# A change to a kernel

A Trainium2 kernel in Tile. Each change is traced through the code before it is run; then its result is given, and at the end why.

## The inputs

From the reference program:

~~~python
D_MODEL = 1024
BATCH = 1
SEQ = 512
DEPTH = 1
GRID_W = 64
CTX_LEN = 256
EPS = 1e-6
ROPE_THETA = 10000.0
V_HEAD_DIM = 128
QK_NOPE_DIM = 128
QK_ROPE_DIM = 64
Q_LORA_RANK = 256
KV_LORA_RANK = 256
MLA_HEADS = D_MODEL // (2 * V_HEAD_DIM)
MLA_WIDTH = MLA_HEADS * V_HEAD_DIM
QK_HEAD_DIM = QK_NOPE_DIM + QK_ROPE_DIM
Q_BLOCK = 128
HGRN_KEY_DIM = 128
HGRN_VAL_DIM = 128
HGRN_HEADS = D_MODEL // (2 * HGRN_VAL_DIM)
HGRN_WIDTH = HGRN_HEADS * HGRN_KEY_DIM
CHUNK = 64
MIX_WIDTH = MLA_WIDTH + HGRN_HEADS * HGRN_VAL_DIM
IN_SIZES = (Q_LORA_RANK, KV_LORA_RANK, QK_ROPE_DIM,
            HGRN_WIDTH, HGRN_WIDTH, HGRN_WIDTH, HGRN_WIDTH, HGRN_WIDTH)
IN_COLS = sum(IN_SIZES)
D_FF = -(-8 * D_MODEL // (3 * 256)) * 256
kernel_name = "hymba_mla_hgrn2_dit_block"
_drawn_inputs = setup_inputs
def setup_inputs(seed: int = 0) -> dict:
    key = jax.random.key(seed)
    ks = jax.random.split(key, 24)
    def nrm(k, shape, scale):
        return jax.random.normal(k, shape, jnp.float32) * scale
    def gain(k, shape):
        return 1.0 + nrm(k, shape, 0.05)
    return {
        "x": nrm(ks[0], (BATCH, SEQ, D_MODEL), 1.0),
        "c": nrm(ks[1], (BATCH, D_MODEL), 1.0),
        "ctx": nrm(ks[2], (BATCH, CTX_LEN, D_MODEL), 1.0),
        "c_ctx": nrm(ks[3], (D_MODEL,), 1.0),
        "w_mod": nrm(ks[4], (DEPTH, D_MODEL, 6 * D_MODEL), 0.5 * D_MODEL ** -0.5),
        "b_mod": nrm(ks[5], (DEPTH, 6 * D_MODEL), 0.02),
        "g_norm_mix": gain(ks[6], (DEPTH, D_MODEL)),
        "g_norm_ffn": gain(ks[7], (DEPTH, D_MODEL)),
        "w_in": nrm(ks[8], (DEPTH, D_MODEL, IN_COLS), D_MODEL ** -0.5),
        "g_q_norm": gain(ks[9], (DEPTH, Q_LORA_RANK)),
        "w_uq": nrm(ks[10], (DEPTH, Q_LORA_RANK, MLA_HEADS * QK_HEAD_DIM), Q_LORA_RANK ** -0.5),
        "g_kv_norm": gain(ks[11], (DEPTH, KV_LORA_RANK)),
        "w_ukv": nrm(ks[12], (DEPTH, KV_LORA_RANK, MLA_HEADS * (QK_NOPE_DIM + V_HEAD_DIM)), KV_LORA_RANK ** -0.5),
        "lb_fwd": nrm(ks[13], (DEPTH + 1, HGRN_WIDTH), 0.1),
        "lb_bwd": nrm(ks[14], (DEPTH + 1, HGRN_WIDTH), 0.1),
        "g_hgrn_norm": gain(ks[15], (DEPTH, HGRN_VAL_DIM)),
        "w_out": nrm(ks[16], (DEPTH, MIX_WIDTH, D_MODEL), MIX_WIDTH ** -0.5),
        "w_gate": nrm(ks[17], (DEPTH, D_MODEL, D_FF), D_MODEL ** -0.5),
        "w_up": nrm(ks[18], (DEPTH, D_MODEL, D_FF), D_MODEL ** -0.5),
        "w_down": nrm(ks[19], (DEPTH, D_FF, D_MODEL), D_FF ** -0.5),
        "g_final": gain(ks[20], (D_MODEL,)),
    }
def setup_inputs(seed=0):
    import zlib
    import numpy as np
    out = dict(_drawn_inputs(seed))
    spreads = {}
    factors = {'ctx': 5.502,
     'c_ctx': 2.919,
     'g_norm_mix': 3.839,
     'g_norm_ffn': 3.576,
     'g_q_norm': 8.0,
     'w_uq': 3.214,
     'g_kv_norm': 8.0,
     'lb_fwd': 7.306,
     'lb_bwd': 7.534,
     'g_hgrn_norm': 7.772}
    for name, (base, spread) in spreads.items():
        noise = np.random.default_rng([zlib.crc32(name.encode()), seed]).standard_normal(out[name].shape)
        drawn = base * np.exp(spread * noise) if base else spread * noise
        out[name] = __import__('jax').numpy.asarray(drawn.astype(out[name].dtype))
    for name, factor in factors.items():
        out[name] = (out[name] * factor).astype(out[name].dtype)
    return out
~~~

## The kernel

This version passes the check below.

~~~python
import math
from contextlib import ExitStack
import numpy as np
import concourse.bass as bass
import concourse.tile as tile
from concourse import mybir
from concourse._compat import with_exitstack
F32 = mybir.dt.float32
F32R = mybir.dt.float32r
I32 = mybir.dt.int32
AF = mybir.ActivationFunctionType
ALU = mybir.AluOpType
AX = mybir.AxisListType
P = 128
DM = 1024
KT = DM // P
NL = 512
NC = 256
NT = NL + NC
NH = 4
CH = 64
NCH = NL // CH
DFF = 2816
FT = DFF // P
EPS = 1e-6
SCALE = 1.0 / math.sqrt(192.0)
UNIT = 1024
NW_IN = 25
VC = {}
_off = 0
for _n, _w in (("c", 8), ("cc", 8), ("bmod", 48), ("gmix", 8), ("gffn", 8), ("gq", 2),
               ("gkv", 2), ("lb", 16), ("gon", 1), ("gfin", 8)):
    VC[_n] = (_off, _off + _w)
    _off += _w
NVEC = _off
CC = {}
_off = 0
for _n, _w in (("ident", 128), ("sel", 2), ("cos", 512), ("sin", 512)):
    CC[_n] = (_off, _off + _w)
    _off += _w
NCST = _off
@with_exitstack
def block_kernel(ctx: ExitStack, tc: tile.TileContext, xT, ctxT, vec, cin, cst, msk, rst, wm, wmt, wi, wqkv, wo, wgu, wd, out):
    nc = tc.nc
    def pool(name, side, bufs=1):
        return tc.alloc_tile_pool(name=name, bufs=bufs, side=side, reuse_waits="tile")
    psum = ctx.enter_context(tc.tile_pool(name="psum", bufs=4, space=bass.MemoryType.PSUM))
    uid = [0]
    def nm(s):
        uid[0] += 1
        return f"{s}_{uid[0]}"
    def big():
        return psum.tile([P, 2, 512], F32, tag="big", name=nm("big"), bufs=2)
    def sm():
        return psum.tile([P, 512], F32, tag="sm", name=nm("sm"), bufs=4)
    L0 = pool("L0", "left")
    cs = L0.tile([P, NCST], F32, name="cs")
    vc = L0.tile([P, NVEC], F32, name="vc")
    ones = L0.tile([P, P], F32, name="ones")
    epst = L0.tile([P, 1], F32, name="epst")
    nc.sync.dma_start(vc, vec)
    nc.vector.memset(ones, 1.0)
    nc.vector.memset(epst, EPS)
    epst2 = L0.tile([P, 1], F32, name="epst2")
    def V(name):
        a, b = VC[name]
        return vc[:, a:b]
    def C(name):
        a, b = CC[name]
        return cs[:, a:b]
    ident = C("ident")
    units = []
    for u in range(NW_IN):
        units.append(("wi", wi[u], UNIT))
    for u in range(4):
        units.append(("wqkv", wqkv[u], UNIT))
    for u in range(8):
        units.append(("wo", wo[u], UNIT))
    for u in range(2 * FT):
        units.append(("wgu", wgu[u], UNIT))
    for n in range(KT):
        for part in range(3):
            w = UNIT if part < 2 else DFF - 2 * UNIT
            units.append(("wd", wd[n][:, part * UNIT : part * UNIT + w], w))
    made = []
    stage = {"pool": L0, "f": 3, "s": 3}
    def make_unit(i):
        kind, src, w = units[i]
        f = L0.tile([P, UNIT], F32, tag="wf", name=nm("wf"), bufs=3)
        nc.sync.dma_start(f[:, :w], src)
        if kind == "wo" and i >= WO0 + 4:
            hi = stage["pool"].tile([P, UNIT], F32R, tag="rh", name=nm("rh"), bufs=4)
            lo = stage["pool"].tile([P, UNIT], F32R, tag="rl", name=nm("rl"), bufs=4)
        elif i == GU0 + 3:
            hi = N2.tile([P, UNIT], F32R, tag="xh", name=nm("xh"), bufs=1)
            lo = N2.tile([P, UNIT], F32R, tag="xl", name=nm("xl"), bufs=1)
        else:
            hi = L0.tile([P, UNIT], F32R, tag="wh", name=nm("wh"), bufs=3)
            lo = L0.tile([P, UNIT], F32R, tag="wl", name=nm("wl"), bufs=3)
        nc.scalar.copy(hi[:, :w], f[:, :w])
        nc.vector.tensor_sub(lo[:, :w], f[:, :w], hi[:, :w].bitcast(F32))
        made.append((hi, lo))
    WO0 = NW_IN + 4
    GU0 = WO0 + 8
    WD0 = GU0 + 2 * FT
    def prefetch(n):
        while len(made) < min(n, len(units)):
            make_unit(len(made))
    def unit(i, ahead=2):
        prefetch(i + 1 + ahead)
        return made[i]
    def mm3(o, L, R, start, stop):
        (lh, ll), (rh, rl) = L, R
        nc.tensor.matmul(o, lh, rh, start=start, stop=False, skip_group_check=True)
        nc.tensor.matmul(o, lh, rl, start=False, stop=False, skip_group_check=True)
        nc.tensor.matmul(o, ll, rh, start=False, stop=stop, skip_group_check=True)
    def sl(t, f):
        return f(t[0]), f(t[1])
    side = []
    def tick(n=1):
        for _ in range(n):
            for g in list(side[:3]):
                if next(g, 1):
                    side.remove(g)
    def drain():
        while side:
            tick()
    def rstd_sums(sqs, ntok):
        nb = ntok // P
        pss = sm()
        for b in range(nb):
            for j, s in enumerate(sqs):
                nc.tensor.matmul(pss[:, 2 * b : 2 * b + 2], s[:, b * P : (b + 1) * P], ones[:, 0:2],
                                 start=(j == 0), stop=(j == len(sqs) - 1), skip_group_check=True)
        return pss[:, 0 : 2 * nb : 2], nb
    def newton(r, t, v, n):
        for _ in range(n):
            nc.vector.tensor_mul(t, r, r)
            nc.vector.scalar_tensor_tensor(t, t, -0.5, v, op0=ALU.mult, op1=ALU.mult)
            nc.vector.scalar_tensor_tensor(r, t, 1.5, r, op0=ALU.add, op1=ALU.mult)
    def rstd_cols(tp, sums, dim, fast=False):
        src, n = sums
        v = tp.tile([P, 4], F32, tag="rs_v", name=nm("rsv"), bufs=2)[:, :n]
        t = tp.tile([P, 4], F32, tag="rs_t", name=nm("rst"), bufs=2)[:, :n]
        r = tp.tile([P, 4], F32, tag="rs_r", name=nm("rsr"), bufs=2)[:, :n]
        if fast:
            nc.scalar.activation(r, src, AF.Sqrt, bias=epst, scale=1.0 / dim)
            nc.vector.tensor_scalar(v, src, 1.0 / dim, EPS, op0=ALU.mult, op1=ALU.add)
            nc.vector.reciprocal(r, r)
            newton(r, t, v, 1)
        else:
            i = tp.tile([P, 4], I32, tag="rs_i", name=nm("rsi"), bufs=2)[:, :n]
            nc.vector.tensor_scalar(v, src, 1.0 / dim, EPS, op0=ALU.mult, op1=ALU.add)
            nc.vector.tensor_scalar(i, v.bitcast(I32), 1, None, op0=ALU.arith_shift_right)
            nc.vector.tensor_scalar(r.bitcast(I32), i, -1.0, float(0x5F3759DF), op0=ALU.mult, op1=ALU.add)
            newton(r, t, v, 3)
        return r, n
    def rstd_diag(tp, cols):
        r, nb = cols
        dg = tp.tile([P, 4, P], F32, tag="rs_d", name=nm("rsd"), bufs=1)
        for b in range(nb):
            if b % 2:
                nc.scalar.activation(dg[:, b, :], ident, AF.Copy, scale=r[:, b : b + 1])
            else:
                nc.vector.tensor_scalar(dg[:, b, :], ident, r[:, b : b + 1], None, op0=ALU.mult)
        return dg, nb
    def rstd_spread(diag):
        dg, nb = diag
        pb = sm()
        for b in range(nb):
            nc.tensor.matmul(pb[:, b * P : (b + 1) * P], ones, dg[:, b, :], start=True, stop=True,
                             skip_group_check=True)
        return pb
    def rstd_bcast(tp, sqs, ntok, dim, fast=False):
        return rstd_spread(rstd_diag(tp, rstd_cols(tp, rstd_sums(sqs, ntok), dim, fast)))
    D = pool("D", "right")
    onh = D.tile([P, NH, NL], F32R, name="onh")
    onl = D.tile([P, NH, NL], F32R, name="onl")
    shg = D.tile([P, NH, NL], F32, name="shg")
    scb = D.tile([P, DM], F32, name="scb")
    E = pool("E", "right")
    cqh = E.tile([P, 2, NL], F32R, name="cqh")
    cql = E.tile([P, 2, NL], F32R, name="cql")
    ckh = E.tile([P, 2, NT], F32R, name="ckh")
    ckl = E.tile([P, 2, NT], F32R, name="ckl")
    B = pool("B", "right")
    hh = B.tile([P, KT, NL], F32R, name="hh")
    hl = B.tile([P, KT, NL], F32R, name="hl")
    gh = B.tile([P, KT, NC], F32R, name="gh")
    gl = B.tile([P, KT, NC], F32R, name="gl")
    A = pool("A", "right")
    xs = A.tile([P, KT, NL], F32, name="xs")
    xc = A.tile([P, KT, NC], F32, name="xc")
    csil = L0.tile([P, KT, 32], F32, name="csil")
    nc.gpsimd.memset(csil, 0.0)
    ce = A.tile([P, 16], F32, name="ce")
    nc.sync.dma_start(cs[:, : CC["cos"][0]], cst[:, : CC["cos"][0]])
    for k in range(KT):
        nc.sync.dma_start(xs[:, k, :], xT[:, k, :])
    def load_wm(u):
        f = A.tile([P, UNIT], F32, tag="wm", name=nm("wm"), bufs=4)
        nc.sync.dma_start(f, wm[u])
        return f
    wms = [load_wm(0), load_wm(1)]
    for k in range(0, KT, 4):
        nc.sync.dma_start(xc[:, k : k + 4, :], ctxT[:, k : k + 4, :])
    prefetch(1)
    wms += [load_wm(2), load_wm(3)]
    nc.scalar.activation(ce, vc[:, 0:16], AF.Exp, scale=-1.0)
    nc.vector.tensor_scalar(ce, ce, 1.0, None, op0=ALU.add)
    nc.vector.reciprocal(ce, ce)
    nc.vector.tensor_mul(csil[:, :, 0:1], vc[:, 0:8].rearrange("p (k o) -> p k o", o=1),
                         ce[:, 0:8].rearrange("p (k o) -> p k o", o=1))
    nc.vector.tensor_mul(csil[:, :, 1:2], vc[:, 8:16].rearrange("p (k o) -> p k o", o=1),
                         ce[:, 8:16].rearrange("p (k o) -> p k o", o=1))
    lb = L0.tile([P, 8], F32, name="lb")
    oml = L0.tile([P, 8], F32, name="oml")
    noml = L0.tile([P, 8], F32, name="noml")
    lm = A.tile([P, 8], F32, name="lm")
    l0 = A.tile([P, 8], F32, name="l0")
    l1 = A.tile([P, 8], F32, name="l1")
    lbv = V("lb")
    nc.vector.tensor_max(lm, lbv[:, 0:8], lbv[:, 8:16])
    nc.vector.tensor_sub(l0, lbv[:, 0:8], lm)
    nc.vector.tensor_sub(l1, lbv[:, 8:16], lm)
    nc.scalar.activation(l0, l0, AF.Exp)
    nc.scalar.activation(l1, l1, AF.Exp)
    nc.vector.tensor_add(l1, l0, l1)
    nc.vector.reciprocal(l1, l1)
    nc.vector.tensor_mul(lb, l0, l1)
    nc.vector.tensor_scalar(oml, lb, -1.0, 1.0, op0=ALU.mult, op1=ALU.add)
    nc.vector.tensor_scalar(noml, lb, 1.0, None, op0=ALU.subtract)
    dummy = A.tile([P, 1], F32, name="dummy")
    nc.scalar.activation(dummy, epst, AF.Sqrt)
    acl = A.tile([P, NL], F32, name="acl")
    acc = A.tile([P, NC], F32, name="acc")
    for k in range(KT):
        sq_ = A.tile([P, NL], F32, tag="t512", name=nm("sql"), bufs=2) if k else acl
        nc.scalar.activation(sq_, xs[:, k, :], AF.Square)
        if k:
            nc.vector.tensor_add(acl, acl, sq_)
    rl, rc = acl, acc
    def modvec(k):
        ps = sm()
        for j in range(2):
            f = wms[2 * k + j]
            for kk in range(4):
                g = kk
                nc.tensor.matmul(ps[32 * g : 32 * g + 32, :256], csil[:, 4 * j + kk, :], f[:, kk * 256 : (kk + 1) * 256],
                                 start=(j == 0), stop=(j == 1), skip_group_check=True, tile_position=(0, 32 * g))
            if 2 * k + j + 4 < 2 * KT:
                wms.append(load_wm(2 * k + j + 4))
        sb = A.tile([P, 256], F32, tag="modsb", name=nm("modsb"), bufs=2)
        nc.vector.tensor_copy(sb, ps[:, :256])
        return sb
    def modsel(k, sb):
        p2 = sm()
        for j in range(2):
            nc.tensor.matmul(p2[:, 2 * j : 2 * j + 2], sb[:, j * P : (j + 1) * P], C("sel"), start=True, stop=True,
                             skip_group_check=True)
        ab = A.tile([P, 4], F32, tag="ab", name=nm("ab"), bufs=3)
        nc.vector.tensor_scalar(ab[:, 0:2], p2[:, 0:2], bm[:, 8 + k : 9 + k], 1.0, op0=ALU.add, op1=ALU.add)
        nc.vector.tensor_scalar(ab[:, 0:2], ab[:, 0:2], V("gmix")[:, k : k + 1], None, op0=ALU.mult)
        nc.vector.tensor_scalar(ab[:, 2:4], p2[:, 2:4], bm[:, k : k + 1], None, op0=ALU.add)
        return ab
    def make_h(src, r, n, k, ab, j, oh, ol):
        t = A.tile([P, n], F32, tag=f"t{n}", name=nm("tl"), bufs=2)
        nc.vector.scalar_tensor_tensor(t, src[:, k, :], ab[:, j : j + 1], r, op0=ALU.mult, op1=ALU.mult)
        nc.scalar.activation(oh[:, k, :], t, AF.Identity, bias=ab[:, 2 + j : 3 + j])
        nc.vector.scalar_tensor_tensor(ol[:, k, :], t, ab[:, 2 + j : 3 + j], oh[:, k, :].bitcast(F32), op0=ALU.add,
                                       op1=ALU.subtract)
    bm = V("bmod")
    Cv = pool("Cv", "left")
    vt = Cv.tile([P, 6, 512], F32, name="vt")
    sb = modvec(0)
    pb = rstd_bcast(A, [acl], NL, DM, fast=True)
    ab = modsel(0, sb)
    make_h(xs, pb, NL, 0, ab, 0, hh, hl)
    nc.scalar.copy(rl, pb)
    for k in range(KT):
        sq_ = A.tile([P, NC], F32, tag="t256", name=nm("sqc"), bufs=2) if k else acc
        nc.scalar.activation(sq_, xc[:, k, :], AF.Square)
        if k:
            nc.vector.tensor_add(acc, acc, sq_)
    pb = rstd_bcast(A, [acc], NC, DM, fast=True)
    nc.scalar.copy(rc, pb[:, :NC])
    make_h(xc, rc, NC, 0, ab, 1, gh, gl)
    g0 = [big(), big()]
    g0c = [sm(), sm()]
    vacc = [g0[0][:, 0, :], g0[0][:, 1, :], g0[1][:, 0, :], g0[1][:, 1, :], g0c[0], g0c[1]]
    nxt = modvec(1)
    for k in range(KT):
        w = unit(k // 2, 1)
        if k + 1 < KT:
            abn = modsel(k + 1, nxt)
            make_h(xs, rl, NL, k + 1, abn, 0, hh, hl)
            make_h(xc, rc, NC, k + 1, abn, 1, gh, gl)
        R = sl(w, lambda t: t[:, (k % 2) * 512 : (k % 2) * 512 + 512])
        for tt in range(6):
            if tt < 4:
                L = (hh[:, k, tt * P : (tt + 1) * P], hl[:, k, tt * P : (tt + 1) * P])
            else:
                L = (gh[:, k, (tt - 4) * P : (tt - 3) * P], gl[:, k, (tt - 4) * P : (tt - 3) * P])
            mm3(vacc[tt], L, R, k == 0, k == KT - 1)
            if tt == 2 and k + 2 < KT:
                nxt = modvec(k + 2)
    for tt in range(6):
        if tt % 2:
            nc.scalar.copy(vt[:, tt, :], vacc[tt])
        else:
            nc.vector.tensor_copy(vt[:, tt, :], vacc[tt])
    A.release()
    mod = L0.tile([P, 4, 8], F32, name="mod")
    nc.sync.dma_start(scb, cin.rearrange("(o c) -> o c", o=1).to_broadcast([P, DM]))
    scs = shg.rearrange("p h t -> p (h t)")[:, :DM]
    nc.scalar.activation(scs, scb, AF.Sigmoid)
    nc.vector.tensor_mul(scb, scb, scs)
    scx = cs[:, CC["cos"][0] : CC["cos"][0] + DM]
    def late_mod(i):
        sc = scb if i < 24 else scx
        f = L0.tile([P, UNIT], F32, tag="wf", name=nm("wl"), bufs=3)
        nc.sync.dma_start(f, wmt[i])
        nc.vector.scalar_tensor_tensor(f, f, 1.0, sc, op0=ALU.mult, op1=ALU.mult,
                                       accum_out=mod[:, i // 8, i % 8 : i % 8 + 1])
        if i % 8 == 7:
            nc.vector.tensor_add(mod[:, i // 8, :], mod[:, i // 8, :], bm[:, 16 + i - 7 : 17 + i])
    HG = pool("HG", "left")
    mk = HG.tile([P, 2, P], I32, name="mk")
    reset = HG.tile([P, 528], F32, name="reset")
    nc.sync.dma_start(reset, rst)
    nc.sync.dma_start(mk, msk)
    nc.sync.dma_start(cs[:, CC["cos"][0] :], cst[:, CC["cos"][0] :])
    fx = []
    for j in range(2):
        t = HG.tile([P, NC + 2], F32, name=f"fx{j}")
        nc.gpsimd.memset(t, 1.0)
        fx.append(t)
    am = []
    for j in range(2):
        t = HG.tile([P, 4, P], F32, name=f"am{j}")
        nc.gpsimd.memset(t, 0.0)
        am.append(t)
    zc = HG.tile([P, NC], F32, name="zc")
    nc.gpsimd.memset(zc, 0.0)
    zr = HG.tile([P, P], F32R, name="zr")
    nc.gpsimd.memset(zr.bitcast(F32), 0.0)
    def project(u, lat=True, ctx_=True, ahead=2):
        w = unit(u, ahead)
        ps = big()
        for k in range(KT):
            L = sl(w, lambda t: t[:, k * P : (k + 1) * P])
            if lat:
                mm3(ps[:, 0, :], L, (hh[:, k, :], hl[:, k, :]), k == 0, k == KT - 1)
            if ctx_:
                mm3(ps[:, 1, :NC], L, (gh[:, k, :], gl[:, k, :]), k == 0, k == KT - 1)
            if k in ((2, 5) if ctx_ else (3,)):
                tick()
        return ps.rearrange("p a b -> p (a b)")
    HU = 4
    def gates(h, d):
        ps = project(HU + 4 * h + d)
        sg = HG.tile([P, NT], F32, tag="sg", name=nm("sg"), bufs=2)
        nc.scalar.activation(sg, ps[:, :NT], AF.Sigmoid)
        return sg
    def hgrn_q(h):
        ps = project(HU + 4 * h + 2, ctx_=False)
        q = HG.tile([P, NL], F32, tag="q", name=nm("q"), bufs=2)
        nc.scalar.copy(q, ps[:, :NL])
        return q
    dirs = {}
    done = {-1}
    def hgrn_dir(h, d, sg, q):
        while h - 1 not in done:
            yield
        col = d * 4 + h
        lbs, oms, nos = lb[:, col : col + 1], oml[:, col : col + 1], noml[:, col : col + 1]
        s3 = sg[:, :NL].rearrange("p (c t) -> p c t", t=CH)
        G = HG.tile([P, 2, NCH, 33], F32, tag="G", name=nm("G"), bufs=1)
        nc.scalar.activation(G[:, 0], s3[:, :, 32::-1], AF.Identity, scale=oms, bias=lbs)
        nc.scalar.activation(G[:, 1], s3[:, :, 31:64], AF.Identity, scale=oms, bias=lbs)
        fc = fx[d]
        nc.scalar.activation(fc[:, 1 : NC + 1], sg[:, NL:NT], AF.Identity, scale=oms, bias=lbs)
        kk = HG.tile([P, NT], F32, tag="kk", name=nm("kk"), bufs=2)
        nc.vector.tensor_scalar(kk, sg, 1.0, nos, op0=ALU.subtract, op1=ALU.mult)
        S = HG.tile([P, 2, NCH, 33], F32, tag="S", name=nm("S"), bufs=2)
        nc.vector.tensor_tensor_scan(S.rearrange("p a c t -> p (a c t)"), G.rearrange("p a c t -> p (a c t)"),
                                     reset, 1.0, op0=ALU.mult, op1=ALU.max)
        I = G
        nc.vector.reciprocal(I, S)
        W = HG.tile([P, NC], F32, tag="W", name=nm("W"), bufs=1)
        if d == 0:
            nc.vector.tensor_tensor_scan(W[:, ::-1], fc[:, 2 : NC + 2][:, ::-1], zc, 1.0, op0=ALU.mult, op1=ALU.max)
        else:
            nc.vector.tensor_tensor_scan(W, fc[:, 0:NC], zc, 1.0, op0=ALU.mult, op1=ALU.max)
        kc = kk[:, NL:NT]
        nc.vector.tensor_mul(kc, kc, W)
        yield
        pt2 = sm()
        cT = HG.tile([P, 2, P], F32, tag="cT", name=nm("cT"), bufs=1)
        for j in range(2):
            nc.tensor.transpose(pt2[:, j * P : (j + 1) * P], kk[:, NL + j * P : NL + (j + 1) * P], ident)
        nc.scalar.copy(cT.rearrange("p j t -> p (j t)"), pt2[:, : 2 * P])
        qt = HG.tile([P, NCH, CH], F32, tag="qt", name=nm("qt"), bufs=2)
        q3 = q.rearrange("p (c t) -> p c t", t=CH)
        k3 = kk[:, :NL].rearrange("p (c t) -> p c t", t=CH)
        if d == 0:
            nc.vector.tensor_mul(k3[:, :, 0:32], k3[:, :, 0:32], S[:, 0, :, 31::-1])
            nc.vector.tensor_mul(k3[:, :, 32:64], k3[:, :, 32:64], I[:, 1, :, 1:33])
            nc.vector.tensor_mul(qt[:, :, 0:32], q3[:, :, 0:32], I[:, 0, :, 31::-1])
            nc.vector.tensor_mul(qt[:, :, 32:64], q3[:, :, 32:64], S[:, 1, :, 1:33])
            eref, elast = S[:, 0, :, 32], S[:, 1, :, 32]
        else:
            nc.vector.tensor_mul(k3[:, :, 0:32], k3[:, :, 0:32], I[:, 0, :, 32:0:-1])
            nc.vector.tensor_mul(k3[:, :, 32:64], k3[:, :, 32:64], S[:, 1, :, 0:32])
            nc.vector.tensor_mul(qt[:, :, 0:32], q3[:, :, 0:32], S[:, 0, :, 32:0:-1])
            nc.vector.tensor_mul(qt[:, :, 32:64], q3[:, :, 32:64], I[:, 1, :, 0:32])
            eref, elast = S[:, 1, :, 32], S[:, 0, :, 32]
        qf = qt.rearrange("p c t -> p (c t)")
        yield
        pt = sm()
        kT = HG.tile([P, 4, P], F32, tag="kT", name=nm("kT"), bufs=1)
        for j in range(4):
            nc.tensor.transpose(pt[:, j * P : (j + 1) * P], kk[:, j * P : (j + 1) * P], ident)
        nc.scalar.copy(kT.rearrange("p j t -> p (j t)"), pt)
        pa = sm()
        nc.tensor.matmul(pa, zr, hh[:, 0, :], start=True, stop=False, skip_group_check=True)
        for j in range(4):
            for g in range(4):
                t0, n = (0, 64) if (g % 2) == d else (32 * (1 - d), 32)
                t0 += j * P + (g // 2) * CH
                s0 = j * P + g * 32
                nc.tensor.matmul(pa[32 * g : 32 * g + 32, t0 : t0 + n], kk[:, s0 : s0 + 32], qf[:, t0 : t0 + n],
                                 start=False, stop=True, skip_group_check=True, tile_position=(0, 32 * g))
        nc.vector.copy_predicated(am[d], mk[:, d : d + 1, :].to_broadcast([P, 4, P]),
                                  pa.rearrange("p (j t) -> p j t", t=P))
        yield
        order = list(range(NCH)) if d == 0 else list(range(NCH - 1, -1, -1))
        vh = vt[:, :, h * P : (h + 1) * P]
        U = HG.tile([P, NCH, P], F32, tag="U", name=nm("U"), bufs=2)
        kv = [sm(), sm()]
        where = {}
        for j in range(2):
            nc.tensor.matmul(kv[1 - d][:, :P], cT[:, j, :], vh[:, 4 + j, :], start=(j == 0), stop=(j == 1),
                             skip_group_check=True)
        where[None] = kv[1 - d][:, :P]
        for par in ((1 - d), d):
            for i, c in enumerate([c for c in order[: NCH - 1] if c % 2 == par]):
                i += par == 1 - d
                t = kv[par][:, i * P : (i + 1) * P]
                r0 = par * CH
                nc.tensor.matmul(t, kT[r0 : r0 + CH, c // 2, :], vh[r0 : r0 + CH, c // 2, :], start=True, stop=True,
                                 skip_group_check=True)
                where[c] = t
        for i in range(NCH):
            cn = order[i]
            t = where[None if i == 0 else order[i - 1]]
            if i == 0:
                nc.vector.tensor_scalar(U[:, cn, :], t, eref[:, cn : cn + 1], None, op0=ALU.mult)
            else:
                c = order[i - 1]
                st = HG.tile([P, P], F32, tag="st", name=nm("st"), bufs=2)
                nc.vector.tensor_add(st, t, U[:, c, :])
                nc.vector.tensor_scalar(U[:, cn, :], st, elast[:, c : c + 1], eref[:, cn : cn + 1], op0=ALU.mult,
                                        op1=ALU.mult)
            if i == 3:
                yield
        dirs[h, d] = (qt, U)
    def hgrn_out(h):
        while (h, 0) not in dirs or (h, 1) not in dirs:
            yield
        a2 = HG.tile([P, 4, P], F32, tag="a2", name=nm("a2"), bufs=1)
        nc.gpsimd.tensor_add(a2, am[0], am[1])
        yield
        yield
        po = sm()
        for j in range(4):
            nc.tensor.matmul(po[:, j * P : (j + 1) * P], vt[:, j, h * P : (h + 1) * P], a2[:, j, :], start=True,
                             stop=False, skip_group_check=True)
            for c in (2 * j, 2 * j + 1):
                for d in range(2):
                    qt, U = dirs[h, d]
                    nc.tensor.matmul(po[:, c * CH : (c + 1) * CH], U[:, c, :], qt[:, c, :], start=False,
                                     stop=(c == 2 * j + 1 and d == 1), skip_group_check=True)
        done.add(h)
        oc = shg[:, h, :]
        sq = HG.tile([P, NL], F32, tag="rs_d", name=nm("sq"), bufs=1)
        nc.scalar.activation(sq, po, AF.Square)
        nc.vector.scalar_tensor_tensor(oc, po, V("gon")[:, 0:1], shg[:, h, :], op0=ALU.mult, op1=ALU.mult)
        yield
        sums = rstd_sums([sq], NL)
        dg = rstd_diag(HG, rstd_cols(HG, sums, P))
        yield
        yield
        pr = rstd_spread(dg)
        nc.vector.tensor_mul(oc, oc, pr)
        nc.scalar.copy(onh[:, h, :], oc)
        nc.vector.tensor_sub(onl[:, h, :], oc, onh[:, h, :].bitcast(F32))
    def hg_unit(h):
        ps = project(HU + 4 * h + 3, ctx_=False)
        nc.scalar.activation(shg[:, h, :], ps[:, :NL], AF.Sigmoid)
        nc.vector.tensor_mul(shg[:, h, :], ps[:, :NL], shg[:, h, :])
    def mla_norm(raw, g, n, oh, ol):
        sqs = []
        for j in range(2):
            q = HG.tile([P, NT], F32, tag="kk", name=nm("msq"), bufs=2)
            nc.scalar.activation(q[:, :n], raw[j][:, :n], AF.Square)
            sqs.append(q)
        yield
        for a in range(0, n, 512):
            w = min(512, n - a)
            sums = rstd_sums([t[:, a : a + w] for t in sqs], w)
            dg = rstd_diag(HG, rstd_cols(HG, sums, 256))
            yield
            yield
            pb = rstd_spread(dg)
            for j in range(2):
                nc.vector.scalar_tensor_tensor(raw[j][:, a : a + w], raw[j][:, a : a + w], g[:, j : j + 1],
                                               pb[:, :w], op0=ALU.mult, op1=ALU.mult)
                nc.scalar.copy(oh[:, j, a : a + w], raw[j][:, a : a + w])
                nc.vector.tensor_sub(ol[:, j, a : a + w], raw[j][:, a : a + w], oh[:, j, a : a + w].bitcast(F32))
    def mla_kpe():
        ps = project(CKU + 4)
        m = HG.tile([P, NL], F32, tag="U", name=nm("kpm"), bufs=2)
        nc.vector.tensor_mul(m[0:64, :], ps[0:64, :NL], C("cos")[0:64, :])
        nc.vector.tensor_mul(m[64:128, :], ps[64:128, :NL], C("sin")[64:128, :])
        m2 = HG.tile([P, NL], F32, tag="qt", name=nm("kpm"), bufs=2)
        nc.scalar.copy(m2[0:64, :], m[64:128, :])
        nc.vector.tensor_add(kr[0:64, :NL], m[0:64, :], m2[0:64, :])
        nc.scalar.copy(kr[0:64, NL:NT], ps[0:64, NL:NT])
    CKU = HU + 16
    kr = E.tile([P, NT], F32, name="kr")
    nm_ = [0]
    def mods(n):
        for _ in range(n):
            if nm_[0] < 24:
                late_mod(nm_[0])
                nm_[0] += 1
    for h in range(NH):
        s0 = gates(h, 0)
        tick()
        s1 = gates(h, 1)
        tick()
        q = hgrn_q(h)
        tick()
        mods(1)
        hg_unit(h)
        tick()
        mods(1)
        side += [hgrn_dir(h, 0, s0, q), hgrn_dir(h, 1, s1, q), hgrn_out(h)]
    raw = []
    for j in range(2):
        ps = project(CKU + j)
        t = HG.tile([P, NT], F32, tag="sg", name=nm("ckr"), bufs=2)
        nc.scalar.copy(t, ps[:, :NT])
        raw.append(t)
        tick()
        mods(1)
    side.append(mla_norm(raw, V("gkv"), NT, ckh, ckl))
    raw = []
    for j in range(2):
        ps = project(CKU + 2 + j, ctx_=False)
        t = HG.tile([P, NL], F32, tag="q", name=nm("cqr"), bufs=2)
        nc.scalar.copy(t[:, :NL], ps[:, :NL])
        raw.append(t)
        tick()
        mods(1)
    mods(1)
    side.append(mla_norm(raw, V("gq"), NL, cqh, cql))
    mla_kpe()
    drain()
    B.release()
    HG.release()
    Cv.release()
    Fp = pool("F", "left")
    qnh = Fp.tile([P, NH, NL], F32R, name="qnh")
    qnl = Fp.tile([P, NH, NL], F32R, name="qnl")
    qs = Fp.tile([P, NH, NL], F32R, name="qs")
    knh = Fp.tile([P, NH, NT], F32R, name="knh")
    knl = Fp.tile([P, NH, NT], F32R, name="knl")
    krh = Fp.tile([P, NT], F32R, name="krh")
    krl = Fp.tile([P, NT], F32R, name="krl")
    vh = Fp.tile([P, 6, 512], F32R, name="vh")
    vl = Fp.tile([P, 6, 512], F32R, name="vl")
    G_ = pool("G", "left")
    QU = NW_IN
    wv = unit(QU)
    wk = unit(QU + 1)
    wq_r = unit(QU + 2, 1)
    wq_n = unit(QU + 3, 0)
    half = lambda w, k: (w[0][:, k * 512 : k * 512 + 512], w[1][:, k * 512 : k * 512 + 512])
    def make_k(h):
        ps = big()
        for k in range(2):
            L = sl(half(wk, k), lambda t: t[:, h * P : (h + 1) * P])
            mm3(ps[:, 0, :], L, (ckh[:, k, :NL], ckl[:, k, :NL]), k == 0, k == 1)
            mm3(ps[:, 1, :NC], L, (ckh[:, k, NL:], ckl[:, k, NL:]), k == 0, k == 1)
        f = ps.rearrange("p a b -> p (a b)")[:, :NT]
        nc.scalar.copy(knh[:, h, :], f)
        nc.vector.tensor_sub(knl[:, h, :], f, knh[:, h, :].bitcast(F32))
    def make_q(h):
        ps = sm()
        for k in range(2):
            L = sl(half(wq_n, k), lambda t: t[:, h * P : (h + 1) * P])
            mm3(ps, L, (cqh[:, k, :], cql[:, k, :]), k == 0, k == 1)
        nc.scalar.activation(qnh[:, h, :], ps, AF.Copy, scale=SCALE)
        nc.vector.scalar_tensor_tensor(qnl[:, h, :], ps, SCALE, qnh[:, h, :].bitcast(F32), op0=ALU.mult,
                                       op1=ALU.subtract)
    def make_qr(p):
        pa, pb = sm(), sm()
        for k in range(2):
            for j, ps in enumerate((pa, pb)):
                c0 = p * 256 + j * P
                L = sl(half(wq_r, k), lambda t: t[:, c0 : c0 + P])
                mm3(ps, L, (cqh[:, k, :], cql[:, k, :]), k == 0, k == 1)
        m1 = G_.tile([P, NT], F32, tag="pp", name=nm("m1"), bufs=3)[:, :NL]
        m2 = G_.tile([P, NT], F32, tag="pp", name=nm("m2"), bufs=3)[:, :NL]
        nc.vector.scalar_tensor_tensor(m1, pa, SCALE, C("cos"), op0=ALU.mult, op1=ALU.mult)
        nc.vector.scalar_tensor_tensor(m2, pb, SCALE, C("sin"), op0=ALU.mult, op1=ALU.mult)
        nc.vector.tensor_add(m1, m1, m2)
        for j in range(2):
            h = 2 * p + j
            a, b = (slice(0, 64), slice(64, 128)) if j == 0 else (slice(64, 128), slice(0, 64))
            nc.scalar.copy(qs[a, h, :], m1[a, :])
            nc.vector.tensor_sub(qs[b, h, :], m1[a, :], qs[a, h, :].bitcast(F32))
    def make_v(tt):
        ps = sm()
        for k in range(2):
            mm3(ps, (ckh[:, k, tt * P : (tt + 1) * P], ckl[:, k, tt * P : (tt + 1) * P]), half(wv, k), k == 0, k == 1)
        nc.scalar.copy(vh[:, tt, :], ps)
        nc.vector.tensor_sub(vl[:, tt, :], ps, vh[:, tt, :].bitcast(F32))
    def wout_mm(ps, n, ks, a, w):
        u = unit(WO0 + n, 2)
        for k in ks:
            L = sl(u, lambda t: t[:, k * P : (k + 1) * P])
            R = (omh[:, k, a : a + w], oml_[:, k, a : a + w]) if k < 4 else (onh[:, k - 4, a : a + w], onl[:, k - 4, a : a + w])
            mm3(ps[:, :w], L, R, k == 4, k == 3)
    def wout_a(n):
        ps = sm()
        wout_mm(ps, n, range(4, 8), 0, NL)
        return ps
    def scores(h, t):
        ps = big()
        qsl = slice(t * P, (t + 1) * P)
        a = slice(0, 64) if h % 2 == 0 else slice(64, 128)
        passes = [(qnh[:, h, qsl], knh[:, h, :]), (qnh[:, h, qsl], knl[:, h, :]), (qnl[:, h, qsl], knh[:, h, :]),
                  (qs[:, h, qsl], krh), (qs[a, h, qsl], krl[a, :])]
        for i, (L, R) in enumerate(passes):
            nc.tensor.matmul(ps[:, 0, :], L, R[:, :NL], start=(i == 0), stop=(i == 4), skip_group_check=True)
            nc.tensor.matmul(ps[:, 1, :NC], L, R[:, NL:], start=(i == 0), stop=(i == 4), skip_group_check=True)
        f = ps.rearrange("p a b -> p (a b)")[:, :NT]
        st = G_.tile([P, 4], F32, tag="ast", name=nm("ast"), bufs=4)
        nc.vector.tensor_reduce(st[:, 0:1], f, AX.X, ALU.max, negate=True)
        p = G_.tile([P, NT], F32, tag="pp", name=nm("pp"), bufs=3)
        nc.scalar.activation(p, f, AF.Exp, bias=st[:, 0:1], accum_out=st[:, 1:2])
        nc.vector.reciprocal(st[:, 2:3], st[:, 1:2])
        nc.vector.tensor_scalar(p, p, st[:, 2:3], None, op0=ALU.mult)
        return p
    def transp(h, t, p, pth, ptl):
        qsl = slice(t * P, (t + 1) * P)
        for a, n in ((0, 4), (4, 2)):
            ps = sm()
            for j in range(n):
                nc.tensor.transpose(ps[:, j * P : (j + 1) * P], p[:, (a + j) * P : (a + j + 1) * P], ident)
            f = ps[:, : n * P].rearrange("p (j t) -> p j t", t=P)
            nc.scalar.copy(pth[:, a : a + n, qsl], f)
            nc.vector.tensor_sub(ptl[:, a : a + n, qsl], f, pth[:, a : a + n, qsl].bitcast(F32))
    def pv(h, pth, ptl):
        ps = sm()
        for j in range(6):
            c = slice(h * P, (h + 1) * P)
            mm3(ps, (vh[:, j, c], vl[:, j, c]), (pth[:, j, :], ptl[:, j, :]), j == 0, j == 5)
        nc.scalar.copy(omh[:, h, :], ps)
        nc.vector.tensor_sub(oml_[:, h, :], ps, omh[:, h, :].bitcast(F32))
    for tt in range(6):
        make_v(tt)
    make_k(0)
    make_qr(0)
    make_q(0)
    nc.scalar.copy(krh[0:64, :], kr[0:64, :])
    nc.scalar.copy(krh[64:128, :], kr[0:64, :])
    nc.vector.tensor_sub(krl[0:64, :], kr[0:64, :], krh[0:64, :].bitcast(F32))
    nc.vector.tensor_sub(krl[64:128, :], kr[0:64, :], krh[0:64, :].bitcast(F32))
    make_qr(1)
    for h in range(1, NH):
        make_k(h)
        make_q(h)
    E.release()
    OM = pool("OM", "right")
    omh = OM.tile([P, NH, NL], F32R, name="omh")
    oml_ = OM.tile([P, NH, NL], F32R, name="oml")
    seq = [(h, t) for h in range(NH) for t in range(4)]
    pt_of = {}
    ps_of = [scores(*seq[0]), scores(*seq[1])]
    late = None
    for i in range(len(seq)):
        if i + 2 < len(seq):
            ps_of.append(scores(*seq[i + 2]))
        mods(1)
        if late is not None:
            pv(late, *pt_of[late])
            late = None
        h, t = seq[i]
        if t == 0:
            pt_of[h] = (G_.tile([P, 6, NL], F32R, tag="pth", name=nm("pth"), bufs=1),
                        G_.tile([P, 6, NL], F32R, tag="ptl", name=nm("ptl"), bufs=1))
        if i == len(seq) - 1:
            mods(24)
            wps = [wout_a(0)]
        transp(h, t, ps_of[i], *pt_of[h])
        if t == 3:
            late = h
    wps.append(wout_a(1))
    pv(late, *pt_of[late])
    G_.release()
    Fp.release()
    X1 = pool("X1", "left")
    x1 = X1.tile([P, KT, NL], F32, name="x1")
    H2 = pool("H2", "left")
    h2h = H2.tile([P, KT, NL], F32R, name="h2h")
    h2l = H2.tile([P, KT, NL], F32R, name="h2l")
    N2 = pool("N2", "left")
    W3 = pool("W3", "left")
    stage["pool"] = W3
    nc.sync.dma_start(x1, xT)
    msc = L0.tile([P, 8], F32, name="msc")
    nc.vector.scalar_tensor_tensor(msc, mod[:, 2, :], 1.0, V("gffn"), op0=ALU.add, op1=ALU.mult)
    sqa = {}
    def add_sq(key, src, n):
        if n == 0:
            t = N2.tile([P, 256], F32, tag=f"sqa{key}", name=nm("sqa"), bufs=1)
            sqa[key] = [t]
            nc.scalar.activation(t, src, AF.Square)
        else:
            t = N2.tile([P, 256], F32, tag="sqt", name=nm("sqt"), bufs=4)
            nc.scalar.activation(t, src, AF.Square)
            if n < KT - 1:
                nc.vector.tensor_add(sqa[key][0], sqa[key][0], t)
            else:
                sqa[key].append(t)
    def wout(n, a, w):
        if n < len(wps):
            ps = wps[n]
        else:
            ps = sm()
            wout_mm(ps, n, range(4, 8), a, w)
        wout_mm(ps, n, range(0, 4), a, w)
        nc.vector.scalar_tensor_tensor(x1[:, n, a : a + w], ps[:, :w], mod[:, 0, n : n + 1], x1[:, n, a : a + w],
                                       op0=ALU.mult, op1=ALU.add)
        for b in range(a, a + w, 256):
            add_sq(b, x1[:, n, b : b + 256], n)
    def norm2(a):
        w = 256
        dg = rstd_diag(N2, rstd_cols(N2, rstd_sums(sqa[a], w), DM, fast=True))
        yield
        pb = rstd_spread(dg)
        for n in range(KT):
            t = N2.tile([P, 256], F32, tag="n2", name=nm("n2"), bufs=2)
            nc.vector.scalar_tensor_tensor(t, x1[:, n, a : a + w], msc[:, n : n + 1], pb[:, :w], op0=ALU.mult,
                                           op1=ALU.mult)
            s = mod[:, 1, n : n + 1]
            nc.scalar.activation(h2h[:, n, a : a + w], t, AF.Identity, bias=s)
            nc.vector.scalar_tensor_tensor(h2l[:, n, a : a + w], t, s, h2h[:, n, a : a + w].bitcast(F32), op0=ALU.add,
                                           op1=ALU.subtract)
    for n in range(4):
        wout(n, 0, NL)
    for n in range(4, KT):
        wout(n, 0, 256)
    for n in range(4, KT):
        wout(n, 256, 256)
        if n == 4:
            side.append(norm2(0))
        tick()
    nc.vector.tensor_copy(scx, scb)
    OM.release()
    D.release()
    W3.release()
    side.append(norm2(256))
    FF = pool("FF", "left")
    ah = FF.tile([P, FT, NL], F32R, name="ah")
    al = FF.tile([P, FT, NL], F32R, name="al")
    def gu_mm(ps, j, u, a, w):
        for k in range(KT):
            L = sl(u, lambda t: t[:, k * P : (k + 1) * P])
            mm3(ps[:, j, a : a + w], L, (h2h[:, k, a : a + w], h2l[:, k, a : a + w]), k == 0, k == KT - 1)
    def gu_act(n, ps):
        sg = FF.tile([P, NL], F32, tag="sgl", name=nm("sgl"), bufs=2)
        nc.scalar.activation(sg, ps[:, 0, :], AF.Silu)
        nc.vector.tensor_mul(sg, sg, ps[:, 1, :])
        nc.scalar.copy(ah[:, n, :], sg)
        nc.vector.tensor_sub(al[:, n, :], sg, ah[:, n, :].bitcast(F32))
    us = [unit(GU0 + i, 3 - i) for i in range(4)]
    pp = [big(), big()]
    for n in range(2):
        for j in range(2):
            gu_mm(pp[n], j, us[2 * n + j], 0, 256)
            tick()
    drain()
    sqa.clear()
    for n in range(2):
        for j in range(2):
            gu_mm(pp[n], j, us[2 * n + j], 256, 256)
        gu_act(n, pp[n])
    for n in range(2, FT):
        ps = big()
        for j in range(2):
            gu_mm(ps, j, unit(GU0 + 2 * n + j), 0, NL)
        gu_act(n, ps)
        if 2 <= n < 10:
            late_mod(22 + n)
    def ffn_down(n, a, w):
        us = [unit(WD0 + 3 * n + j, 2 - j) for j in range(3)]
        ps = sm()
        for k in range(FT):
            L = sl(us[k // 8], lambda t: t[:, (k % 8) * P : (k % 8 + 1) * P])
            mm3(ps[:, :w], L, (ah[:, k, a : a + w], al[:, k, a : a + w]), k == 0, k == FT - 1)
            if k % 8 == 7:
                tick()
        nc.vector.scalar_tensor_tensor(x1[:, n, a : a + w], ps[:, :w], mod[:, 3, n : n + 1], x1[:, n, a : a + w],
                                       op0=ALU.mult, op1=ALU.add)
        for b in range(a, a + w, 256):
            add_sq(b, x1[:, n, b : b + 256], n)
    nc.scalar.activation(epst2, epst, AF.Sqrt)
    def final(a):
        w = 256
        dg = rstd_diag(N2, rstd_cols(N2, rstd_sums(sqa[a], w), DM, fast=True))
        yield
        pb = rstd_spread(dg)
        for n in range(KT):
            nc.vector.scalar_tensor_tensor(x1[:, n, a : a + w], x1[:, n, a : a + w], V("gfin")[:, n : n + 1],
                                           pb[:, :w], op0=ALU.mult, op1=ALU.mult)
            if n % 2:
                e = nc.sync if n % 4 == 1 else nc.scalar
                e.dma_start(out[a // 256, :, n - 1 : n + 1, :], x1[:, n - 1 : n + 1, a : a + w])
    for n in range(KT - 1):
        ffn_down(n, 0, NL)
    ffn_down(KT - 1, 0, 256)
    side.append(final(0))
    ffn_down(KT - 1, 256, 256)
    side.append(final(256))
    drain()
    FF.release()
    N2.release()
    H2.release()
    X1.release()
    L0.release()
def _shape_constants():
    c = np.zeros((P, NCST), np.float32)
    c[:, CC["ident"][0] : CC["ident"][1]] = np.eye(P, dtype=np.float32)
    inv = (1.0 / (np.float32(10000.0) ** (np.arange(0, 32, 2, dtype=np.float32) / np.float32(32)))).astype(np.float32)
    n = np.arange(NL)
    ang = np.concatenate([(n // 64).astype(np.float32)[:, None] * inv, (n % 64).astype(np.float32)[:, None] * inv], 1)
    cos, sin = np.cos(ang.astype(np.float64)), np.sin(ang.astype(np.float64))
    for d in range(64):
        a, i = d // 32, d % 32
        f = a * 16 + i % 16
        sg = -1.0 if i < 16 else 1.0
        for r in (d, d + 64):
            c[r, CC["cos"][0] : CC["cos"][1]] = cos[:, f]
            c[r, CC["sin"][0] : CC["sin"][1]] = sg * sin[:, f]
    r = np.zeros((16, 33), np.float32)
    r[:, 0] = 1.0
    rst = np.ascontiguousarray(np.broadcast_to(r.reshape(1, -1), (P, 528)))
    a = CC["sel"][0]
    for p in range(P):
        if p % 32 < 2:
            c[p, a + p % 32] = 1.0
    s, t = np.meshgrid(np.arange(P), np.arange(P), indexing="ij")
    same = (s // CH) == (t // CH)
    m = np.zeros((P, 2, P), np.int32)
    m[:, 0, :] = same & (s <= t)
    m[:, 1, :] = same & (s >= t)
    return c, m, rst
def _tiles(w):
    k, n = w.shape
    return w.reshape(k // P, P, n // P, P).transpose(2, 1, 0, 3).reshape(n // P, P, k)
def kernel(**inputs):
    import concourse.bacc as bacc
    from concourse.bass_utils import run_bass_kernel_spmd
    f = {k: np.asarray(v) for k, v in inputs.items()}
    ct = np.ascontiguousarray
    w_in, w_mod = f["w_in"][0], f["w_mod"][0]
    kt = lambda w: w.reshape(KT, P, -1).transpose(1, 0, 2)
    col = lambda v: v.reshape(-1, P).T
    arr = {}
    arr["xT"] = ct(kt(f["x"][0].T))
    arr["ctxT"] = ct(kt(f["ctx"][0].T))
    arr["vec"] = ct(np.concatenate([
        col(f["c"][0]), col(f["c_ctx"]), col(f["b_mod"][0]), col(f["g_norm_mix"][0]), col(f["g_norm_ffn"][0]),
        col(f["g_q_norm"][0]), col(f["g_kv_norm"][0]),
        col(f["lb_fwd"][0]), col(f["lb_bwd"][0]), col(f["lb_fwd"][1]), col(f["lb_bwd"][1]),
        col(f["g_hgrn_norm"][0]), col(f["g_final"])], axis=1))
    arr["cin"] = ct(f["c"][0])
    arr["cst"], arr["msk"], arr["rst"] = _shape_constants()
    mods = kt(w_mod)
    wm = []
    for k in range(KT):
        g = np.concatenate([mods[:, :, DM + k * P : DM + (k + 1) * P], mods[:, :, k * P : (k + 1) * P]], axis=2)
        wm += [g[:, 0:4].reshape(P, UNIT), g[:, 4:8].reshape(P, UNIT)]
    arr["wm"] = ct(np.stack(wm))
    arr["wmt"] = ct(w_mod[:, 2 * DM :].T.reshape(32, P, DM))
    names = ("cq", "ckv", "kpe", "hq", "hi", "hg", "ff", "fb")
    sizes = (256, 256, 64, 512, 512, 512, 512, 512)
    offs = np.cumsum((0,) + sizes)
    part = {n: w_in[:, offs[i] : offs[i + 1]] for i, n in enumerate(names)}
    hi = kt(part["hi"])
    wi = [hi[:, 2 * j : 2 * j + 2].reshape(P, UNIT) for j in range(4)]
    tl = {n: _tiles(part[n]) for n in ("cq", "ckv", "hq", "hg", "ff", "fb")}
    for h in range(NH):
        wi += [tl["ff"][h], tl["fb"][h], tl["hq"][h], tl["hg"][h]]
    swap = np.arange(64) ^ 16
    kp = part["kpe"]
    wi += [tl["ckv"][0], tl["ckv"][1], tl["cq"][0], tl["cq"][1], _tiles(np.concatenate([kp, kp[:, swap]], axis=1))[0]]
    arr["wi"] = ct(np.stack(wi))
    wq = f["w_uq"][0].reshape(2, P, NH, 192).transpose(1, 0, 2, 3)
    wkv = f["w_ukv"][0].reshape(2, P, NH, 256).transpose(1, 0, 2, 3)
    rp = wq[..., 128:]
    rs = rp[..., swap]
    rr = np.concatenate([rp[:, :, 0:2].reshape(P, 2, P), rs[:, :, 0:2].reshape(P, 2, P),
                         rp[:, :, 2:4].reshape(P, 2, P), rs[:, :, 2:4].reshape(P, 2, P)], axis=2)
    arr["wqkv"] = ct(np.stack([wkv[..., 128:].reshape(P, UNIT), wkv[..., :128].reshape(P, UNIT),
                               rr.reshape(P, UNIT), wq[..., :128].reshape(P, UNIT)]))
    arr["wo"] = ct(_tiles(f["w_out"][0]))
    wg, wu = _tiles(f["w_gate"][0]), _tiles(f["w_up"][0])
    arr["wgu"] = ct(np.stack([wg, wu], axis=1).reshape(2 * FT, P, UNIT))
    arr["wd"] = ct(_tiles(f["w_down"][0]))
    nc = bacc.Bacc("TRN2", target_bir_lowering=False, num_devices=1)
    args, feed = [], {}
    for name, a in arr.items():
        feed[f"in_{name}_dram"] = a
        args.append(nc.dram_tensor(f"in_{name}_dram", a.shape, mybir.dt.from_np(a.dtype), kind="ExternalInput").ap())
    args.append(nc.dram_tensor("out_0_dram", (2, P, KT, 256), F32, kind="ExternalOutput").ap())
    with tile.TileContext(nc) as tc:
        block_kernel(tc, *args)
    r = run_bass_kernel_spmd(nc, [feed], core_ids=[0])
    o = r.results[0]["out_0_dram"]
    return ct(o.transpose(0, 3, 2, 1).reshape(1, NL, DM))
~~~

## The check

Each version is built for the chip and then run in the instruction-level simulator with its race detector on. The run must end, and the outputs must be finite and agree with the reference within bounds. A version can fail by a data race, a semaphore race, a deadlock, NaN or inf, wrong values, a read of memory that it has not written, or a refusal by the build. The simulator fills memory that was never written with NaN and refuses most reads of bytes that still belong to an earlier tile. Tile gives a tile its slot at its first write; tiles of one tag take their slots in the order in which the code first writes them, while other ready work may be reordered; a deadlock over slots is found when the kernel is built. The race detector takes semaphore waits and drains, with what follows from them, as order. Queue order serves between TensorE's matmuls and transposes, except in the row-tile case below; on another engine it does not order a compute instruction's write after an earlier compute instruction's read, whatever the distance. It also counts as data races, when nothing orders them, two engines on one PSUM bank and 32-partition quadrant, reads included; two matmuls from different row tiles of one tiling mode into one bank and quadrant; and two Pool instructions in which different Q7 cores both read or both write the same 16 partitions, the cores being counted from each operand's start partition. A wait on an engine's compute instruction covers its earlier compute instructions. Most reads of SBUF or PSUM bytes last written under another tensor's name are refused, padding included.

## Change 1, to the kernel above

~~~diff
--- before.py
+++ after.py
@@ -191,7 +191,7 @@
     A = pool("A", "right")
     xs = A.tile([P, KT, NL], F32, name="xs")
     xc = A.tile([P, KT, NC], F32, name="xc")
-    csil = L0.tile([P, KT, 32], F32, name="csil")
+    csil = A.tile([P, KT, 32], F32, name="csil")
     nc.gpsimd.memset(csil, 0.0)
     ce = A.tile([P, 16], F32, name="ce")
     nc.sync.dma_start(cs[:, : CC["cos"][0]], cst[:, : CC["cos"][0]])
@@ -358,12 +358,12 @@
         return ps.rearrange("p a b -> p (a b)")
     HU = 4
     def gates(h, d):
-        ps = project(HU + 4 * h + d)
+        ps = project(HU + 3 * h + d + (4 if h else 0))
         sg = HG.tile([P, NT], F32, tag="sg", name=nm("sg"), bufs=2)
         nc.scalar.activation(sg, ps[:, :NT], AF.Sigmoid)
         return sg
     def hgrn_q(h):
-        ps = project(HU + 4 * h + 2, ctx_=False)
+        ps = project(HU + 3 * h + 2 + (4 if h else 0), ctx_=False)
         q = HG.tile([P, NL], F32, tag="q", name=nm("q"), bufs=2)
         nc.scalar.copy(q, ps[:, :NL])
         return q
@@ -474,31 +474,51 @@
         yield
         po = sm()
         for j in range(4):
-            nc.tensor.matmul(po[:, j * P : (j + 1) * P], vt[:, j, h * P : (h + 1) * P], a2[:, j, :], start=True,
-                             stop=False, skip_group_check=True)
-            for c in (2 * j, 2 * j + 1):
-                for d in range(2):
-                    qt, U = dirs[h, d]
-                    nc.tensor.matmul(po[:, c * CH : (c + 1) * CH], U[:, c, :], qt[:, c, :], start=False,
-                                     stop=(c == 2 * j + 1 and d == 1), skip_group_check=True)
+            t = po[:, j * P : (j + 1) * P]
+            nc.tensor.matmul(t, a2[:, j, :], vt[:, j, h * P : (h + 1) * P], start=True, stop=False,
+                             skip_group_check=True)
+            for d in range(2):
+                qt, U = dirs[h, d]
+                for g in range(2):
+                    c = 2 * j + g
+                    nc.tensor.matmul(t[g * CH : (g + 1) * CH, :], qt[:, c, :], U[:, c, :], start=False,
+                                     stop=(g == 1 and d == 1), skip_group_check=True, tile_position=(0, g * CH))
         done.add(h)
-        oc = shg[:, h, :]
-        sq = HG.tile([P, NL], F32, tag="rs_d", name=nm("sq"), bufs=1)
-        nc.scalar.activation(sq, po, AF.Square)
-        nc.vector.scalar_tensor_tensor(oc, po, V("gon")[:, 0:1], shg[:, h, :], op0=ALU.mult, op1=ALU.mult)
-        yield
-        sums = rstd_sums([sq], NL)
-        dg = rstd_diag(HG, rstd_cols(HG, sums, P))
-        yield
-        yield
-        pr = rstd_spread(dg)
-        nc.vector.tensor_mul(oc, oc, pr)
-        nc.scalar.copy(onh[:, h, :], oc)
-        nc.vector.tensor_sub(onl[:, h, :], oc, onh[:, h, :].bitcast(F32))
-    def hg_unit(h):
-        ps = project(HU + 4 * h + 3, ctx_=False)
-        nc.scalar.activation(shg[:, h, :], ps[:, :NL], AF.Sigmoid)
-        nc.vector.tensor_mul(shg[:, h, :], ps[:, :NL], shg[:, h, :])
+        sq = HG.tile([P, P], F32, tag="st", name=nm("osq"), bufs=2)
+        ss = HG.tile([P, 4], F32, tag="rs_s", name=nm("oss"), bufs=1)
+        for j in range(4):
+            nc.scalar.activation(sq, po[:, j * P : (j + 1) * P], AF.Square, accum_out=ss[:, j : j + 1])
+        rr, _ = rstd_cols(HG, (ss, 4), P)
+        w = HG.tile([P, 4, P], F32, tag="rs_d", name=nm("ow"), bufs=1)
+        for j in range(4):
+            nc.vector.scalar_tensor_tensor(w[:, j, :], po[:, j * P : (j + 1) * P], rr[:, j : j + 1],
+                                           shg[:, j, h * P : (h + 1) * P], op0=ALU.mult, op1=ALU.mult)
+        yield
+        yield
+        yield
+        pt = sm()
+        for j in range(4):
+            nc.tensor.transpose(pt[:, j * P : (j + 1) * P], w[:, j, :], ident)
+        gon = V("gon")[:, 0:1]
+        nc.scalar.activation(onh[:, h, :], pt, AF.Copy, scale=gon)
+        nc.vector.scalar_tensor_tensor(onl[:, h, :], pt, gon, onh[:, h, :].bitcast(F32), op0=ALU.mult,
+                                       op1=ALU.subtract)
+    def hg_pass():
+        acc = [big(), big()]
+        acc = [acc[0][:, 0, :], acc[0][:, 1, :], acc[1][:, 0, :], acc[1][:, 1, :]]
+        for u in range(4):
+            w = unit(HU + 3 + u)
+            for tt in range(4):
+                for kk in range(2):
+                    k = 2 * u + kk
+                    mm3(acc[tt], (hh[:, k, tt * P : (tt + 1) * P], hl[:, k, tt * P : (tt + 1) * P]),
+                        sl(w, lambda t: t[:, kk * 512 : kk * 512 + 512]), k == 0, k == KT - 1)
+                if tt == 1:
+                    tick()
+                if u == 3:
+                    nc.scalar.activation(shg[:, tt, :], acc[tt], AF.Sigmoid)
+                    nc.vector.tensor_mul(shg[:, tt, :], acc[tt], shg[:, tt, :])
+            tick()
     def mla_norm(raw, g, n, oh, ol):
         sqs = []
         for j in range(2):
@@ -543,10 +563,10 @@
         q = hgrn_q(h)
         tick()
         mods(1)
-        hg_unit(h)
-        tick()
         mods(1)
         side += [hgrn_dir(h, 0, s0, q), hgrn_dir(h, 1, s1, q), hgrn_out(h)]
+        if h == 0:
+            hg_pass()
     raw = []
     for j in range(2):
         ps = project(CKU + j)
@@ -902,11 +922,13 @@
     sizes = (256, 256, 64, 512, 512, 512, 512, 512)
     offs = np.cumsum((0,) + sizes)
     part = {n: w_in[:, offs[i] : offs[i + 1]] for i, n in enumerate(names)}
-    hi = kt(part["hi"])
+    hi, hg = kt(part["hi"]), kt(part["hg"])
     wi = [hi[:, 2 * j : 2 * j + 2].reshape(P, UNIT) for j in range(4)]
-    tl = {n: _tiles(part[n]) for n in ("cq", "ckv", "hq", "hg", "ff", "fb")}
+    tl = {n: _tiles(part[n]) for n in ("cq", "ckv", "hq", "ff", "fb")}
     for h in range(NH):
-        wi += [tl["ff"][h], tl["fb"][h], tl["hq"][h], tl["hg"][h]]
+        wi += [tl["ff"][h], tl["fb"][h], tl["hq"][h]]
+        if h == 0:
+            wi += [hg[:, 2 * j : 2 * j + 2].reshape(P, UNIT) for j in range(4)]
     swap = np.arange(64) ^ 16
     kp = part["kpe"]
     wi += [tl["ckv"][0], tl["ckv"][1], tl["cq"][0], tl["cq"][1], _tiles(np.concatenate([kp, kp[:, swap]], axis=1))[0]]
~~~

### Trace

1. The diff, hunk by hunk.
   - `csil` moves from pool `L0` to pool `A`: 8·32·4 = 1024 bytes per partition.
   - `gates` and `hgrn_q` index units with `HU + 3 * h + ... + (4 if h else 0)`.
   - `hgrn_out`: `po` now has tokens on partitions; new column tiles `(0, g * CH)`; `sq` takes tag `st`, `ss` new tag `rs_s`, `w` tag `rs_d`; rows are scaled by `shg[:, j, h * P : (h + 1) * P]`, then transposed through an `sm` bank.
   - `hg_unit` gives way to `hg_pass`: two `big` tiles (four banks), units HU+3 to HU+6, writing `shg[:, tt, :]`.
   - The head loop drops `hg_unit` and one `tick`; at h = 0 it calls `hg_pass()` after `side +=`.
   - The host repacks `wi`.

2. `csil`: the only readers are the matmuls in `modvec`, whose last call is `modvec(k + 2)` at k = 5, before `A.release()`. The left side loses the 1024 bytes that the right side gains, so the sum while `A` lives is unchanged. Later `L0` is smaller, which outweighs the 16-byte `rs_s`.

3. Unit order. Head 0 uses HU+0, 1, 2; the pass uses HU+3..6; head 1 uses 3+4 = HU+7, 8, 9; head 2 HU+10..12; head 3 HU+13..15; `CKU = HU + 16`. The host list is 4 + 3 + 4 + 9 + 5 = 25 = `NW_IN`, in that same order. Units are requested in rising order, and `ahead=2` keeps three live in three `wh` slots. The mapping matches.

4. `po` arithmetic. `matmul(t, a2[:, j, :], vt[...])` gives [token, value], the transpose of the old product. `matmul(t[g*CH:...], qt[:, c, :], U[:, c, :])` has K = 128, M = 64, output partitions 64g, which agrees with `tile_position=(0, g * CH)`. Could a later j's `start=True` damage an earlier j? The Trainium skill's page on PSUM says that the flag clears written-bits over the bank and not data, and each j is complete before the next starts. Within one j, the first matmul covers all 128 partitions of its columns, so the following four add. Every one of these matmuls uses row position 0, hence no pair from different row tiles.

5. `po` readers. ScalarE Squares write `ss`; `rstd_cols` reads all of `ss`; the VectorE products need `rr`. So the two engines reach the bank in data order. For `pt`, `onl` reads `onh`, so VectorE follows ScalarE there. Each VectorE instruction has one PSUM tensor input. The operands are legal.

6. Does `hg_pass` hold both `big` slots while a side generator wants one? The generators call only `sm()`. No cycle there.

7. `rs_d` has one slot, and `w` stays live over three yields. For head 3, `mla_norm` can write its `dg` tile in code order before the transposes of `w` are issued. Those transposes need `w` and an `sm` slot, neither of which depends on `dg`, since `pss` is freed by `rstd_cols`. Other ready work may pass the waiting `dg` write. No slot cycle follows.

8. Who writes `shg` before `hgrn_out` reads it? The old `hg_unit(h)` ran before `side +=` for the same head, so the sigmoid-gated row preceded every reader. Now `side += [...]` comes first and `hg_pass()` second, and `hg_pass` itself ticks. Its ticks are one at `tt == 1` and one at the end of each u.
   - u = 0: ticks 1, 2. u = 1: ticks 3, 4. u = 2: ticks 5, 6. u = 3: tick 7 inside `tt == 1`, tick 8 at the end.

9. Generators for head 0; `side[:3]` holds exactly `dir0`, `dir1`, `out0`, and `-1` is in `done`.
   - Ticks 1 to 4: each `hgrn_dir` stops at its yields after `kc`, after `qf`, after `copy_predicated`, and at `i == 3`.
   - Tick 5: both directions set `dirs[h, d]` and end. `out0`, third in the copied list, leaves its `while`, issues `a2`, and stops at its first yield.
   - Tick 6: `out0` stops at its second yield.
   - Tick 7: `out0` issues `po`, the Squares, `rstd_cols`, and the four products that read `shg[:, j, 0:P]` for j = 0..3.

10. What has been written when tick 7 runs? At u = 3, tt = 0, the sigmoid and multiply for `shg[:, 0, :]` have been issued. At tt = 1 the line `if tt == 1: tick()` stands above `if u == 3:`, so `shg[:, 1, :]` has not received its gate, and tt = 2, 3 come later still. The only earlier writer of `shg` is `scs = shg.rearrange(...)[:, :DM]`: 1024 elements, that is rows 0 and 1. Row 1 therefore holds sigmoid values of `c`, and rows 2 and 3 hold nothing at all.

11. Can Tile's ordering repair this? Tile tracks dependencies in traced order, so the reads at tick 7 come before the later writes in the trace, and those writes become writes after reads. No schedule may move them ahead of the reads. The product for j = 2 reads `shg[:, 2, 0:128]`, which no instruction has written, on every schedule. `D` is the first pool on the right side and `shg` holds its space throughout, so nothing else filled those bytes under this name. The values would go on into `w`, the transposes, and `onh`.

12. The remaining heads. Head 1 onward adds its generators after the whole pass, so their reads of `shg` are good. After head 1's `side +=`, `gates(2, 0)` ticks twice inside `project` before writing its `sg` tile, so `hgrn_dir(1, ·)` has read its own `sg`. Head 2's generators sit behind `out1`, but all three directions' places in `side[:3]` still let both start at the first tick.

13. Weighing. The arithmetic, unit order, slots and banks close. The read of `shg[:, 2, :]` and `shg[:, 3, :]` by head 0's products precedes their first write with certainty, on every schedule, and stale row 1 would by itself give wrong values. The forecast is a failure on a read of never-written memory; the NaN that fills such bytes is its symptom and the nearest alternative label.

Verdict before the run: it reads memory that it has not written, or goes out of bounds (chance of passing: 4 in 100).

### Result

The version read memory that it had not written, or went out of bounds.

~~~text
RuntimeError: Attempt to read data for sbuf tensor shg_74 (id: 13) accessed memory that's uninitialized
~~~

## Trying a fix

Steps 9 to 11 found it: `shg_74` in the message is the tile named `shg`, whose rows 2 and 3 head 0's products read at tick 7, before `hg_pass` writes them. `hgrn_out(0)` must join `side` after the pass; both `hgrn_dir` generators may stay ahead of it.

~~~diff
--- before.py
+++ after.py
@@ -565,7 +565,8 @@
         mods(1)
         mods(1)
-        side += [hgrn_dir(h, 0, s0, q), hgrn_dir(h, 1, s1, q), hgrn_out(h)]
+        side += [hgrn_dir(h, 0, s0, q), hgrn_dir(h, 1, s1, q)]
         if h == 0:
             hg_pass()
+        side.append(hgrn_out(h))
     raw = []
     for j in range(2):
~~~

The pass's eight ticks now end both head 0 directions at the fifth, and no reader of `shg` runs before row 3 is gated. `hgrn_out(0)` then needs six of head 1's eight ticks. Later heads keep their order; an output's last two steps overlap the next head's start, with its `sm` tile traced first. No space changes. A fault of values or slots that the first error hid remains the risk, but the recount shows none. Chance of passing: 86 in 100.

The patched version passed the check.

The run confirms that head 0's output reads only gated rows, and that no second fault was hidden; the patched version was not run on a chip. The patch cures the order and keeps both directions under the pass. It gives up the first steps of `hgrn_out(0)` there, which move under head 1's projections. Skipping the `tt == 1` tick at u = 3 is another place to mend, untested.

## Why change 1 failed

The deciding rule is that Tile tracks dependencies in traced order: a read traced before the write does not wait for it. The old `hg_unit(h)` protected these lines by writing the head's gate before `side +=`. A chip would gate row 1 with the wrong values and rows 2 and 3 with leftover bytes: wrong results by the code, not run.

The trace in hindsight. The forecast was right, and by the true cause. Steps 8 to 11 decided it, and they hold. The trace named no second fault, and the patched version's pass shows none. It leaves the new `po` column tiles, the `rs_d` use and both `big` slots as the change had them, with both directions of head 0 still advancing inside the pass; that settles the doubts of steps 4, 6 and 7 for the check, though not for the chip.

To carry over. When a producer that fills a whole tensor in one pass is moved after consumer generators are queued, count its own ticks against their yields, and check that every row a consumer reads is written in code order before that tick.
